# A change to a kernel

A Trainium2 kernel in Tile for eight cores. Each change is traced through the code before it is run; then its result is given, and at the end why.

## The inputs

From the reference program:

~~~python
D_MODEL = 2048
BATCH = 1
SEQ = 256
DEPTH = 1
D_MIX = D_MODEL
D_CONV = D_MIX // 2
CONV_GROUPS = 16
CONV_WIDTH = 3
D_MLSTM = D_MIX - D_CONV
MLSTM_HEADS = 4
MLSTM_HEAD_DIM = D_MLSTM // MLSTM_HEADS
MLSTM_CHUNK = 64
N_KEYS = 128
N_EXPERTS = N_KEYS * N_KEYS
PEER_HEADS = 8
PEER_TOPK = 16
D_KEY = 256
PEER_BLOCK = 128
EPS = 1e-6
D_IN_PROJ = 3 * D_CONV + 4 * D_MLSTM + 2 * MLSTM_HEADS
kernel_name = "hymba_conv_mlstm_peer_layer"
_drawn_inputs = setup_float32
def setup_float32(seed: int = 0) -> dict:
    key = jax.random.key(0)
    ks = jax.random.split(key, 16)
    f32 = jnp.float32
    nrm = lambda k, shape, s: jax.random.normal(k, shape, f32) * s
    x = jax.random.normal(ks[0], (BATCH, SEQ, D_MODEL), f32)
    norm_mix_g = 1.0 + nrm(ks[1], (DEPTH, D_MODEL), 0.02)
    w_in = nrm(ks[2], (DEPTH, D_MODEL, D_IN_PROJ), D_MODEL ** -0.5)
    b_igate = nrm(ks[3], (DEPTH, MLSTM_HEADS), 0.1)
    b_fgate = jnp.linspace(3.0, 6.0, MLSTM_HEADS, dtype=f32)[None, :] + nrm(ks[4], (DEPTH, MLSTM_HEADS), 0.1)
    conv_w = nrm(ks[5], (DEPTH, CONV_WIDTH, D_CONV), CONV_WIDTH ** -0.5)
    mlstm_norm_g = 1.0 + nrm(ks[6], (DEPTH, D_MLSTM), 0.02)
    w_out = nrm(ks[7], (DEPTH, D_MIX, D_MODEL), D_MIX ** -0.5)
    norm_ffn_g = 1.0 + nrm(ks[8], (DEPTH, D_MODEL), 0.02)
    w_query = nrm(ks[9], (DEPTH, D_MODEL, PEER_HEADS * D_KEY), D_MODEL ** -0.5)
    sub_keys_1 = nrm(ks[10], (DEPTH, N_KEYS, D_KEY // 2), (D_KEY // 2) ** -0.5)
    sub_keys_2 = nrm(ks[11], (DEPTH, N_KEYS, D_KEY // 2), (D_KEY // 2) ** -0.5)
    expert_u = nrm(ks[12], (DEPTH, N_EXPERTS, D_MODEL), D_MODEL ** -0.5)
    expert_v = nrm(ks[13], (DEPTH, N_EXPERTS, D_MODEL), PEER_HEADS ** -0.5)
    norm_final_g = 1.0 + nrm(ks[14], (D_MODEL,), 0.02)
    return {"x": x, "norm_mix_g": norm_mix_g, "w_in": w_in, "b_igate": b_igate,
            "b_fgate": b_fgate, "conv_w": conv_w, "mlstm_norm_g": mlstm_norm_g,
            "w_out": w_out, "norm_ffn_g": norm_ffn_g, "w_query": w_query,
            "sub_keys_1": sub_keys_1, "sub_keys_2": sub_keys_2, "expert_u": expert_u,
            "expert_v": expert_v, "norm_final_g": norm_final_g}
def setup_float32(seed=0):
    import zlib
    import numpy as np
    out = dict(_drawn_inputs(seed))
    spreads = {}
    factors = {'b_igate': 200.0, 'mlstm_norm_g': 11.384, 'norm_final_g': 21.516, 'norm_ffn_g': 11.915}
    for name, (base, spread) in spreads.items():
        noise = np.random.default_rng([zlib.crc32(name.encode()), seed]).standard_normal(out[name].shape)
        drawn = base * np.exp(spread * noise) if base else spread * noise
        out[name] = __import__('jax').numpy.asarray(drawn.astype(out[name].dtype))
    for name, factor in factors.items():
        out[name] = (out[name] * factor).astype(out[name].dtype)
    return out
def setup_inputs():
    return {k: jnp.asarray(v).astype(jnp.bfloat16) for k, v in setup_float32(0).items()}
~~~

## The kernel

This version passes the check below. Lines that stand in the diff are not repeated here, as marked.

~~~python
# ... lines 1 to 12 stand in the diff
EPS = 1e-6
KB = 1024
def input_shard_spec():
    return {
        "norm_ffn_g": (None, ALL),
        "mlstm_norm_g": (None, ALL),
        "conv_w": (None, None, ALL),
        "b_igate": (None, ("core_a", "core_b")),
        "b_fgate": (None, ("core_a", "core_b")),
        "w_out": (None, None, ALL),
        "w_query": (None, None, ALL),
        "expert_u": (None, ALL, None),
        "expert_v": (None, ALL, None),
    }
# ... lines 27 to 33 stand in the diff
        ps = st.enter_context(tc.psum_pool(name="ps", bufs=8))
# ... lines 35 to 96 stand in the diff
        G.memset(cap[:], 0.0)
        G.affine_select(out=cap[:], in_=cap[:], pattern=[[1, 256]], compare_op=ALU.is_ge, fill=-1e30,
                        base=0, channel_multiplier=-1)
        sel = C.tile([128, 16], BF, name="sel")
        selt = C.tile([128, 16], F32, name="selt")
        V.tensor_reduce(out=selt[:], in_=idf[:].rearrange("p (r a) -> p a r", a=16), op=ALU.add, axis=AX.X)
# ... lines 103 to 123 stand in the diff
        V.scalar_tensor_tensor(out=junk2[:], in0=x[1][:], scalar=1.0, in1=x[1][:], op0=ALU.mult, op1=ALU.mult,
                               accum_out=ss[:, 1:2])
        rs = C.tile([128, 2], F32, name="rs")
        def rsqrt(out, in_, scale, tmp):
            V.tensor_scalar(out=tmp, in0=in_, scalar1=scale, scalar2=EPS, op0=ALU.mult, op1=ALU.add)
            A.activation(tmp, tmp, ACT.Ln)
            A.activation(out, tmp, ACT.Exp, scale=-0.5)
        tmp2 = C.tile([128, 2], F32, name="tmp2")
        rsqrt(rs[:], ss[:], 1.0 / 2048, tmp2[:])
# ... lines 133 to 139 stand in the diff
                for t in range(2):
                    o = j * 256 + t * 128
                    T.matmul(b[:, o:o + 128], lhsT=x[t][:, (k + j) * 128:(k + j + 1) * 128], rhs=dg[:, t], start=True, stop=True)
            b3 = b[:].rearrange("p (j f) -> p j f", j=2)
            if (k // 2) % 2 == 0:
                V.tensor_tensor(out=xnT[:, k:k + 2, :], in0=b3, in1=gmix[:, k:k + 2].unsqueeze(2).broadcast_to([128, 2, 256]), op=ALU.mult)
# ... lines 146 to 165 stand in the diff
            for q in shape[1:]:
                n *= q
            by = (n * mybir.dt.size(dt) + 31) // 32 * 32
            t = R2.tile(list(shape), dt, name=name, offset=noff[0])
# ... lines 170 to 183 stand in the diff
        wg = C.tile([128, 16, 2], BF, name="wg")
        for i in range(2):
            V.tensor_copy(wg[:, :, i:i + 1], wg8[:, :, bass.ds((pv // 2) + 4 * i, 1)])
        gp = bank("gp")
        for k in range(16):
            T.matmul(gp[0:2, 0:256], lhsT=wg[:, k], rhs=xnT[:, k], start=k == 0, stop=k == 15)
        biasf = C.tile([2, 1], F32, name="biasf")
        V.tensor_copy(biasf[:], bias[:])
        gsb = scr("gsb", (2, 256))
        V.tensor_scalar(out=gsb[:], in0=gp[0:2, 0:256], scalar1=biasf[:, 0:1], scalar2=None, op0=ALU.add)
        gb = bank("gb")
# ... lines 195 to 200 stand in the diff
        A.activation(t1[:], t1[:], ACT.Exp, scale=-1.0)
# ... lines 202 to 210 stand in the diff
        V.tensor_tensor_scan(out=Mx[:], data0=av[:], data1=av[:], initial=0.0, op0=ALU.max, op1=ALU.max)
        acol = C.tile([128, 2], F32, name="acol")
        t2 = scr("t2", (128, 128))
        for l in range(2):
            V.scalar_tensor_tensor(out=t2[:], in0=av[:, l * 128:(l + 1) * 128], scalar=1.0, in1=idf[:], op0=ALU.mult,
                                   op1=ALU.mult, accum_out=acol[:, l:l + 1])
        D = scr("D", (128, 384))
        V.scalar_tensor_tensor(out=D[:, 0:256], in0=Mx[:], scalar=acol[:, 0:1], in1=cap[:], op0=ALU.subtract, op1=ALU.min, reverse0=True)
        V.scalar_tensor_tensor(out=D[:, 256:384], in0=Mx[:, 128:256], scalar=acol[:, 1:2], in1=cap[:, 0:128], op0=ALU.subtract, op1=ALU.min, reverse0=True)
        A.activation(D[:], D[:], ACT.Exp)
# ... lines 221 to 286 stand in the diff
        V.scalar_tensor_tensor(out=cy[:], in0=cu[:, 1:257], scalar=cw[:, 1:2], in1=cy[:], op0=ALU.mult, op1=ALU.add)
# ... lines 288 to 359 stand in the diff
        for g in range(4):
            V.max(v16[:, g, 0:8], sc3[:, g])
            V.max_index(x16[:, g, 0:8], v16[:, g, 0:8], sc3[:, g])
            V.match_replace(rep[:, g], v16[:, g, 0:8], sc3[:, g], -3.0e38)
            V.max(v16[:, g, 8:16], rep[:, g])
            V.max_index(x16[:, g, 8:16], v16[:, g, 8:16], rep[:, g])
        xf = C.tile([128, 4, 16], F32, name="xf")
        V.tensor_copy(xf[:], x16[:])
        cand = R3.tile([128, 2, 16, 16], F32, name="cand", offset=2 * KB)
        cand2 = R3.tile([128, 2, 256], F32, name="cand2", offset=4 * KB)
        sc = C.tile([128, 2, 16], F32, name="sc")
        ci = C.tile([128, 2, 16], U32, name="ci")
        for t in range(2):
            V.tensor_tensor(out=cand[:, t], in0=v16[:, 2 * t].unsqueeze(2).broadcast_to([128, 16, 16]),
                            in1=v16[:, 2 * t + 1].unsqueeze(1).broadcast_to([128, 16, 16]), op=ALU.add)
            cf = cand[:, t].rearrange("p a b -> p (a b)")
            V.max(sc[:, t, 0:8], cf)
            V.max_index(ci[:, t, 0:8], sc[:, t, 0:8], cf)
            V.match_replace(cand2[:, t], sc[:, t, 0:8], cf, -3.0e38)
# ... lines 379 to 384 stand in the diff
        V.tensor_scalar(out=ab[:, :, 1], in0=ci[:], scalar1=15, scalar2=None, op0=ALU.bitwise_and)
        V.tensor_copy(abf[:], ab[:])
        eq = [R3.tile([128, 16, 16], F32, name=f"eq{i}", offset=(6 + i) * KB) for i in range(2)]
        for t in range(2):
            for i in range(2):
                e = eq[i]
# ... lines 391 to 416 stand in the diff
            for u in range(4):
# ... lines 418 to 447 stand in the diff
        gfin = R3.tile([16, 2048], BF, name="gfin", offset=0)
        S.dma_start(out=gfin[:], in_=ins["norm_final_g"][:].unsqueeze(0).broadcast_to([16, 2048]))
        for t in range(2):
            z = RU.tile([16, 4, 512], F32, name=f"z{t}", offset=0)
            Fo = RU.tile([16, 2048], BF, name=f"Fo{t}", offset=(8 + 4 * t) * KB)
            F = R2.tile([128, 2048], BF, name=f"F{t}", offset=4 * t * KB)
            zs = C.tile([16, 4], F32, name=f"zs{t}")
            for d in range(4):
                n = (t * 4 + d) % 4
                b = bank("yp")
                for i in range(16):
                    T.matmul(b[:], lhsT=act[:, i, t * 128:(t + 1) * 128], rhs=vv[d][:, i], start=i == 0, stop=i == 15)
                Y = R2.tile([128, 512], BF, name=f"Y{t}{d}", offset=8448 + n * KB)
                V.tensor_copy(Y[:, 0:256], b[:, 0:256])
                A.activation(Y[:, 256:512], b[:, 256:512], ACT.Copy)
# ... lines 463 to 473 stand in the diff
            rsqrt(zr[:], zr[:], 1.0 / 2048, zt[:])
            V.tensor_scalar(out=Fo[:, 0:1024], in0=z[:, 0:2].rearrange("p a b -> p (a b)"), scalar1=zr[:, 0:1], scalar2=None, op0=ALU.mult)
            A.activation(Fo[:, 1024:2048], z[:, 2:4].rearrange("p a b -> p (a b)"), ACT.Copy, scale=zr[:, 0:1])
            tile_mesh_allgather_device(tc, F[:], Fo[:], "R a c -> S (R a) c", replica_groups=RG, stream="c")
            S.dma_start(out=outs[0][0, t * 128:(t + 1) * 128, :], in_=F[:])
~~~

## The check

Each version is built for the chip and then run in the instruction-level simulator with its race detector on. The run must end, and the outputs must be finite and agree with the reference within bounds. A version can fail by a data race, a semaphore race, a deadlock, NaN or inf, wrong values, a read of memory that it has not written, or a refusal by the build. The simulator fills memory that was never written with NaN and refuses most reads of bytes that still belong to an earlier tile. Tile gives a tile its slot at its first write; tiles of one tag take their slots in the order in which the code first writes them, while other ready work may be reordered; a deadlock over slots is found when the kernel is built.

## Change 1, to the kernel above

~~~diff
--- before.py
+++ after.py
@@ -1,12 +1,12 @@
 from concourse import mybir, bass
 from concourse.kernels.custom_comms.mesh import tile_mesh_allgather_device, tile_mesh_alltoall_device
+from contextlib import ExitStack
 RG = [list(range(8))]
 ALL = ("core_a", "core_b", "hbm")
 F32 = mybir.dt.float32
 BF = mybir.dt.bfloat16
 H = mybir.dt.float16
 U32 = mybir.dt.uint32
-I32 = mybir.dt.int32
 ACT = mybir.ActivationFunctionType
 ALU = mybir.AluOpType
 AX = mybir.AxisListType
@@ -27,7 +27,9 @@
 def kernel(tc, ins, outs):
     nc = tc.nc
     V, A, G, T, S = nc.vector, nc.scalar, nc.gpsimd, nc.tensor, nc.sync
-    from contextlib import ExitStack
+    def after(inst, first, sync):
+        cls = mybir.DependencyClass.Sync if sync else mybir.DependencyClass.NoSync
+        tc.add_manual_dep(inst.ins, first.ins.name, mybir.DependencyInfo(cls, mybir.DependencyReason.DATA), reason="order")
     with ExitStack() as st:
         pool = lambda n, **k: st.enter_context(tc.sbuf_pool(name=n, bufs=1, **k))
         UTp, RV, RU, R2, R3, RWO, RWQ, C = [pool(n) for n in ("UT", "RV", "RU", "R2", "R3", "RWO", "RWQ", "C")]
@@ -35,62 +37,54 @@
         def bank(name, tag="m", bufs=6):
             return ps.tile([128, 512], F32, name=name, tag=tag, bufs=bufs)
         pid = S.partition_id()
-        hd = pid // 2
         x_in = ins["x"][0]
-        x = [RV.tile([128, 2048], BF, name=f"x{t}", offset=(44 + 4 * t) * KB) for t in range(2)]
+        x = [RV.tile([128, 2048], BF, name=f"x{t}", offset=(30 + 4 * t) * KB) for t in range(2)]
         for t in range(2):
             S.dma_start(out=x[t][:], in_=x_in[t * 128:(t + 1) * 128, :])
         w_in = ins["w_in"][0].rearrange("(k p) c -> p k c", p=128)
-        def wgrp(name, off, ncol, at):
-            t = RV.tile([128, 16, ncol], BF, name=name, offset=at * KB)
-            S.dma_start(out=t[:], in_=w_in[:, :, bass.ds(off, ncol)])
+        wg8 = RV.tile([128, 16, 8], BF, name="wg8", offset=28 * KB)
+        S.dma_start(out=wg8[:], in_=w_in[:, :, 7168:7176])
+        def wgrp(name, off, at):
+            t = RV.tile([128, 16, 128], BF, name=name, offset=at * KB)
+            S.dma_start(out=t[:], in_=w_in[:, :, bass.ds(pid * 128 + off, 128)])
             return t
-        wq = wgrp("wq", hd * 256 + 3072, 256, 0)
-        wk = wgrp("wk", hd * 256 + 4096, 256, 8)
-        wg8 = RV.tile([128, 16, 8], BF, name="wg8", offset=40 * KB)
-        S.dma_start(out=wg8[:], in_=w_in[:, :, 7168:7176])
-        oth = hd * 256 + ((pid + 1) % 2) * 128
-        wv0 = wgrp("wv0", pid * 128 + 5120, 128, 16)
-        wv1 = wgrp("wv1", oth + 5120, 128, 20)
-        wo = wgrp("wo", pid * 128 + 6144, 128, 36)
-        wcx = wgrp("wcx", pid * 128, 128, 24)
-        wcc = wgrp("wcc", pid * 128 + 2048, 128, 32)
-        wcb = wgrp("wcb", pid * 128 + 1024, 128, 28)
-        rows = C.tile([32, 128], BF, name="rows")
-        A.dma_start(out=rows[0:16, :], in_=ins["norm_mix_g"][0].rearrange("(k p) -> k p", p=128))
-        A.dma_start(out=rows[16:18, :], in_=ins["norm_ffn_g"][0].rearrange("(k p) -> k p", p=128))
-        A.dma_start(out=rows[18:19, :], in_=ins["mlstm_norm_g"][:, :])
-        A.dma_start(out=rows[19:22, :], in_=ins["conv_w"][0])
-        bias = C.tile([2, 1], BF, name="bias")
-        A.dma_start(out=bias[0:1, :], in_=ins["b_igate"][:, :])
-        A.dma_start(out=bias[1:2, :], in_=ins["b_fgate"][:, :])
-        sk = C.tile([128, 2, 128], BF, name="sk")
-        A.dma_start(out=sk[:, 0], in_=ins["sub_keys_1"][0])
-        A.dma_start(out=sk[:, 1], in_=ins["sub_keys_2"][0])
+        wq = wgrp("wq", 3072, 0)
+        wk = wgrp("wk", 4096, 4)
+        wv = wgrp("wv", 5120, 8)
+        wo = wgrp("wo", 6144, 12)
+        wcx = wgrp("wcx", 0, 16)
+        wcc = wgrp("wcc", 2048, 20)
+        wcb = wgrp("wcb", 1024, 24)
         xown = C.tile([128, 2, 256], BF, name="xown")
         S.dma_start(out=xown[:], in_=x_in.rearrange("(t p) c -> p t c", p=128)[:, :, bass.ds(pid * 256, 256)])
         wout = RWO.tile([128, 16, 256], BF, name="wout", offset=0)
         S.dma_start(out=wout[:], in_=ins["w_out"][0].rearrange("(k p) c -> p k c", p=128))
         wqry = RWQ.tile([128, 16, 256], BF, name="wqry", offset=0)
         S.dma_start(out=wqry[:], in_=ins["w_query"][0].rearrange("(k p) c -> p k c", p=128))
-        ut = [UTp.tile([128, 16, 128], BF, name=f"ut{e}") for e in range(16)]
-        un = []
-        for e in range(16):
-            t = RU.tile([128, 2048], BF, name=f"un{e}", offset=(e % 4) * 4 * KB)
-            S.dma_start(out=t[:], in_=ins["expert_u"][0, e * 128:(e + 1) * 128, :])
-            un.append(t)
+        rows = C.tile([32, 128], BF, name="rows")
+        G.dma_start(out=rows[0:16, :], in_=ins["norm_mix_g"][0].rearrange("(k p) -> k p", p=128))
+        G.dma_start(out=rows[16:18, :], in_=ins["norm_ffn_g"][0].rearrange("(k p) -> k p", p=128))
+        G.dma_start(out=rows[18:19, :], in_=ins["mlstm_norm_g"][:, :])
+        G.dma_start(out=rows[19:22, :], in_=ins["conv_w"][0])
+        bias = C.tile([2, 1], BF, name="bias")
+        G.dma_start(out=bias[0:1, :], in_=ins["b_igate"][:, :])
+        G.dma_start(out=bias[1:2, :], in_=ins["b_fgate"][:, :])
+        sk = C.tile([128, 2, 128], BF, name="sk")
+        G.dma_start(out=sk[:, 0], in_=ins["sub_keys_1"][0])
+        G.dma_start(out=sk[:, 1], in_=ins["sub_keys_2"][0])
         idf = C.tile([128, 128], F32, name="idf")
         idb = C.tile([128, 128], BF, name="idb")
-        G.memset(idf[:], 1.0)
-        G.affine_select(out=idf[:], in_=idf[:], pattern=[[-1, 128]], compare_op=ALU.is_equal, fill=0.0,
-                        base=0, channel_multiplier=1)
-        V.tensor_copy(idb[:], idf[:])
         onef = C.tile([128, 128], F32, name="onef")
         oneh = C.tile([128, 128], H, name="oneh")
         oneb = C.tile([128, 128], BF, name="oneb")
-        G.memset(onef[:], 1.0)
-        G.memset(oneh[:], 1.0)
-        G.memset(oneb[:], 1.0)
+        V.memset(onef[:], 1.0)
+        V.memset(oneh[:], 1.0)
+        V.memset(oneb[:], 1.0)
+        warm = C.tile([128, 1], F32, name="warm")
+        A.activation(warm[:], onef[:, 0:1], ACT.Ln)
+        G.affine_select(out=idf[:], in_=onef[:], pattern=[[-1, 128]], compare_op=ALU.is_equal, fill=0.0,
+                        base=0, channel_multiplier=1)
+        V.tensor_copy(idb[:], idf[:])
         iota = C.tile([128, 128], H, name="iota")
         G.iota(iota[:], pattern=[[1, 128]], base=0, channel_multiplier=0, allow_small_or_imprecise_dtypes=True)
         cap = C.tile([128, 256], F32, name="cap")
@@ -103,21 +97,16 @@
         V.tensor_copy(sel[:], selt[:])
         i16 = C.tile([128, 16, 16], F32, name="i16")
         G.iota(i16[:], pattern=[[0, 16], [1, 16]], base=0, channel_multiplier=0, allow_small_or_imprecise_dtypes=True)
-        euler = C.tile([128, 32], F32, name="euler")
-        G.memset(euler[:], 2.718281828459045)
+        wb = bank("wb", "t", 2)
+        for i in range(24):
+            T.matmul(wb[:, 0:128], lhsT=oneb[:], rhs=oneb[:], start=True, stop=True)
         colp = bank("colp", "t", 2)
         col = C.tile([128, 32], F32, name="col")
         colpb = colp[:].bitcast(BF)
         T.transpose(colpb[:, 0:22], rows[0:22, :], idb[0:22, 0:22])
         V.tensor_copy(col[:, 0:22], colpb[:, 0:22])
         gmix, gffn, gml, cw = col[:, 0:16], col[:, 16:18], col[:, 18:19], col[:, 19:22]
-        skT = C.tile([128, 2, 128], BF, name="skT")
-        skp = bank("skp", "t", 2)
-        skpb = skp[:].bitcast(BF)
-        for i in range(2):
-            T.transpose(skpb[:, i * 128:(i + 1) * 128], sk[:, i], idb[:])
-        V.tensor_copy(skT[:], skpb[:, 0:256].rearrange("p (a b) -> p a b", a=2))
-        junk = RV.tile([128, 2048], BF, name="junk", offset=60 * KB)
+        junk = RV.tile([128, 2048], BF, name="junk", offset=46 * KB)
         ss = C.tile([128, 2], F32, name="ss")
         A.activation(junk[:], x[0][:], ACT.Square, accum_out=ss[:, 0:1])
         junk2 = R3.tile([128, 2048], BF, name="junk2", offset=0)
@@ -133,7 +122,7 @@
         dg = C.tile([128, 2, 128], H, name="dg")
         for t in range(2):
             V.tensor_scalar(out=dg[:, t], in0=idf[:], scalar1=rs[:, t:t + 1], scalar2=None, op0=ALU.mult)
-        xnT = RV.tile([128, 16, 256], H, name="xnT", offset=52 * KB)
+        xnT = RV.tile([128, 16, 256], H, name="xnT", offset=38 * KB)
         for k in range(0, 16, 2):
             b = bank(f"xp{k}")
             for j in range(2):
@@ -146,20 +135,13 @@
             else:
                 for j in range(2):
                     A.activation(xnT[:, k + j, :], b3[:, j], ACT.Copy, scale=gmix[:, k + j:k + j + 1])
-        sm = C.tile([128, 2], F32, name="sm")
-        V.tensor_scalar(out=sm[:], in0=rs[:], scalar1=1.0, scalar2=None, op0=ALU.min)
-        ssq = C.tile([128, 2], F32, name="ssq")
-        V.scalar_tensor_tensor(out=ssq[:], in0=sm[:], scalar=EPS, in1=sm[:], op0=ALU.mult, op1=ALU.mult)
-        def bcast_tok(out_tile, colv, nm):
+        def bcast_tok(colv, nm):
             d2 = C.tile([128, 2, 128], F32, name="d2" + nm, tag="d2")
             for t in range(2):
                 V.tensor_scalar(out=d2[:, t], in0=idf[:], scalar1=colv[:, t:t + 1], scalar2=None, op0=ALU.mult)
             b = bank("bc" + nm)
             T.matmul(b[:, 0:256], lhsT=onef[:], rhs=d2[:].rearrange("p a b -> p (a b)"), start=True, stop=True)
-            for o, e in out_tile:
-                e(o, b[:, 0:256])
-        sbc = C.tile([128, 256], F32, name="sbc")
-        bcast_tok([(sbc[:], A.copy)], sm, "s")
+            return b[:, 0:256]
         noff = [0]
         def scr(name, shape=(128, 256), dt=F32):
             n = 1
@@ -170,14 +152,6 @@
             noff[0] += by
             assert noff[0] <= 24832, noff[0]
             return t
-        qT = scr("qT", (128, 2, 256), H)
-        kT = scr("kT", (128, 2, 256), H)
-        for w, dst, scale in ((wq, qT, 1.0), (wk, kT, 1.0 / 16)):
-            b = bank("qk")
-            for h in range(2):
-                for k in range(16):
-                    T.matmul(b[:, h * 256:(h + 1) * 256], lhsT=w[:, k, h * 128:(h + 1) * 128], rhs=xnT[:, k], start=k == 0, stop=k == 15)
-            A.activation(dst[:], b[:].rearrange("p (h f) -> p h f", h=2), ACT.Copy, scale=scale)
         selr = scr("selr", (2, 2, 128))
         V.tensor_copy(selr[:], idf[0:2, 0:2].unsqueeze(2).broadcast_to([2, 2, 128]))
         pv = V.partition_id()
@@ -195,6 +169,25 @@
         for i in range(2):
             T.matmul(gb[:, i * 256:(i + 1) * 256], lhsT=selr[:, i], rhs=gsb[:], start=True, stop=True)
         ib, fb = gb[:, 0:256], gb[:, 256:512]
+        def proj(w, b, o):
+            for k in range(16):
+                T.matmul(b[:, o:o + 256], lhsT=w[:, k], rhs=xnT[:, k], start=k == 0, stop=k == 15)
+        qk = RV.tile([128, 2, 256], H, name="qk", offset=29 * KB)
+        qkp = bank("qkp")
+        proj(wq, qkp, 0)
+        proj(wk, qkp, 256)
+        A.activation(qk[:, 0], qkp[:, 0:256], ACT.Copy)
+        V.tensor_scalar(out=qk[:, 1], in0=qkp[:, 256:512], scalar1=1.0 / 16, scalar2=None, op0=ALU.mult)
+        QK = RV.tile([128, 8, 512], H, name="QK", offset=50 * KB)
+        tile_mesh_allgather_device(tc, QK[:], qk[:].rearrange("p a b -> p (a b)"), "R p f -> S p R f", replica_groups=RG, stream="a")
+        vp = bank("vp")
+        for l in range(2):
+            for k in range(16):
+                T.matmul(vp[:, l * 128:(l + 1) * 128], lhsT=xnT[:, k, l * 128:(l + 1) * 128], rhs=wv[:, k], start=k == 0, stop=k == 15)
+        vs = scr("vs", (128, 2, 128), H)
+        A.activation(vs[:], vp[:, 0:256].rearrange("p (l f) -> p l f", l=2), ACT.Copy)
+        VG = RV.tile([128, 8, 256], H, name="VG", offset=58 * KB)
+        tile_mesh_allgather_device(tc, VG[:], vs[:].rearrange("p a b -> p (a b)"), "R p f -> S p R f", replica_groups=RG, stream="b")
         lf = scr("lf")
         t1 = scr("t1")
         A.activation(t1[:], fb, ACT.Abs)
@@ -202,9 +195,7 @@
         A.activation(t1[:], t1[:], ACT.Ln, bias=1.0)
         V.scalar_tensor_tensor(out=lf[:], in0=fb, scalar=0.0, in1=t1[:], op0=ALU.min, op1=ALU.subtract)
         Bc = scr("Bc")
-        one2 = scr("one2")
-        G.memset(one2[:], 1.0)
-        V.tensor_tensor_scan(out=Bc[:], data0=one2[:], data1=lf[:], initial=0.0, op0=ALU.mult, op1=ALU.add)
+        V.tensor_tensor_scan(out=Bc[:], data0=onef[:, 0:1].broadcast_to([128, 256]), data1=lf[:], initial=0.0, op0=ALU.mult, op1=ALU.add)
         av = scr("av")
         V.tensor_tensor(out=av[:], in0=ib, in1=Bc[:], op=ALU.subtract)
         Mx = scr("Mx")
@@ -221,66 +212,57 @@
         em = scr("em")
         V.tensor_tensor(out=em[:], in0=Bc[:], in1=Mx[:], op=ALU.add)
         A.activation(em[:], em[:], ACT.Exp, scale=-1.0)
+        op_ = bank("op")
+        proj(wo, op_, 0)
+        sg = scr("sg")
+        V.tensor_scalar(out=sg[:], in0=op_[:, 0:256], scalar1=-1.0, scalar2=40.0, op0=ALU.mult, op1=ALU.min)
+        A.activation(sg[:], sg[:], ACT.Exp)
+        A.activation(sg[:], sg[:], ACT.Ln, bias=1.0)
+        qks = scr("qks", (128, 2, 512), H)
+        V.tensor_copy(qks[:], QK[:, bass.ds((pv // 2) * 2, 2), :])
+        vo = scr("vo", (128, 1, 256), H)
+        V.tensor_copy(vo[:], VG[:, bass.ds((pv // 2) * 2 + (pv + 1) % 2, 1), :])
         sp = bank("sp")
         for l in range(2):
             o = 256 if l else 0
             n = 128 if l else 256
             for h in range(2):
-                T.matmul(sp[:, o:o + n], lhsT=kT[:, h, l * 128:(l + 1) * 128], rhs=qT[:, h, l * 128:256], start=h == 0, stop=h == 1)
+                T.matmul(sp[:, o:o + n], lhsT=qks[:, h, 256 + l * 128:256 + (l + 1) * 128], rhs=qks[:, h, l * 128:256], start=h == 0, stop=h == 1)
         SD = scr("SD", (128, 384), H)
         V.tensor_tensor(out=SD[:], in0=sp[:, 0:384], in1=D[:], op=ALU.mult)
-        vp = bank("vp")
-        for l in range(2):
-            for i, w in enumerate((wv0, wv1)):
-                o = l * 256 + i * 128
-                for k in range(16):
-                    T.matmul(vp[:, o:o + 128], lhsT=xnT[:, k, l * 128:(l + 1) * 128], rhs=w[:, k], start=k == 0, stop=k == 15)
-        vs = scr("vs", (128, 2, 256), H)
-        A.activation(vs[:], vp[:].rearrange("p (l f) -> p l f", l=2), ACT.Copy)
-        op_ = bank("op")
-        for k in range(16):
-            T.matmul(op_[:, 0:256], lhsT=wo[:, k], rhs=xnT[:, k], start=k == 0, stop=k == 15)
-        sg = scr("sg")
-        V.tensor_scalar(out=sg[:], in0=op_[:, 0:256], scalar1=-1.0, scalar2=80.0, op0=ALU.mult, op1=ALU.min)
-        A.activation(sg[:], sg[:], ACT.Exp)
-        V.tensor_scalar(out=sg[:], in0=sg[:], scalar1=1.0, scalar2=None, op0=ALU.add)
         hp = bank("hp")
         for v in range(2):
-            T.matmul(hp[:, v * 256:(v + 1) * 256], lhsT=vs[:, 0, v * 128:(v + 1) * 128], rhs=SD[:, 0:256], start=True, stop=False)
-            T.matmul(hp[:, v * 256 + 128:(v + 1) * 256], lhsT=vs[:, 1, v * 128:(v + 1) * 128], rhs=SD[:, 256:384], start=False, stop=True)
+            w0, w1 = (vs[:, 0], vs[:, 1]) if v == 0 else (vo[:, 0, 0:128], vo[:, 0, 128:256])
+            T.matmul(hp[:, v * 256:(v + 1) * 256], lhsT=w0, rhs=SD[:, 0:256], start=True, stop=False)
+            T.matmul(hp[:, v * 256 + 128:(v + 1) * 256], lhsT=w1, rhs=SD[:, 256:384], start=False, stop=True)
         np_ = bank("np")
         T.matmul(np_[:, 0:256], lhsT=oneh[:], rhs=SD[:, 0:256], start=True, stop=False)
         T.matmul(np_[:, 128:256], lhsT=oneh[:], rhs=SD[:, 256:384], start=False, stop=True)
         den = scr("den")
         V.scalar_tensor_tensor(out=den[:], in0=np_[:, 0:256], scalar=-1.0, in1=em[:], op0=ALU.mult, op1=ALU.max)
         V.tensor_tensor(out=den[:], in0=np_[:, 0:256], in1=den[:], op=ALU.max)
-        rden = scr("rden")
-        V.reciprocal(rden[:], den[:])
+        V.tensor_scalar(out=den[:], in0=den[:], scalar1=1e12, scalar2=1e-3, op0=ALU.min, op1=ALU.mult)
+        V.tensor_tensor(out=den[:], in0=den[:], in1=den[:], op=ALU.mult)
         sq = scr("sq", (128, 2, 256), BF)
         A.activation(sq[:], hp[:].rearrange("p (v f) -> p v f", v=2), ACT.Square)
         mp = bank("mp")
         for v in range(2):
             T.matmul(mp[:, 0:256], lhsT=oneb[:], rhs=sq[:, v], start=v == 0, stop=v == 1)
         fs = scr("fs")
-        V.scalar_tensor_tensor(out=fs[:], in0=mp[:, 0:256], scalar=1.0 / 256, in1=rden[:], op0=ALU.mult, op1=ALU.mult)
-        V.tensor_tensor(out=fs[:], in0=fs[:], in1=rden[:], op=ALU.mult)
-        V.tensor_scalar(out=fs[:], in0=fs[:], scalar1=EPS, scalar2=None, op0=ALU.add)
+        V.scalar_tensor_tensor(out=fs[:], in0=mp[:, 0:256], scalar=1.0 / 256, in1=den[:], op0=ALU.mult, op1=ALU.add)
         A.activation(fs[:], fs[:], ACT.Ln)
-        A.activation(fs[:], fs[:], ACT.Exp, scale=-0.5)
-        rsg = scr("rsg")
-        V.reciprocal(rsg[:], sg[:])
-        V.tensor_tensor(out=rsg[:], in0=rsg[:], in1=rden[:], op=ALU.mult)
-        V.tensor_tensor(out=fs[:], in0=fs[:], in1=rsg[:], op=ALU.mult)
+        V.scalar_tensor_tensor(out=fs[:], in0=fs[:], scalar=-0.5, in1=sg[:], op0=ALU.mult, op1=ALU.subtract)
+        A.activation(fs[:], fs[:], ACT.Exp)
         mT = C.tile([128, 256], H, name="mT")
         V.scalar_tensor_tensor(out=mT[:], in0=hp[:, 0:256], scalar=gml, in1=fs[:], op0=ALU.mult, op1=ALU.mult)
         cxp, ccp = bank("cxp"), bank("cxp")
-        for w, b in ((wcx, cxp[:, 0:256]), (wcc, cxp[:, 256:512]), (wcb, ccp[:, 0:256])):
-            for k in range(16):
-                T.matmul(b, lhsT=w[:, k], rhs=xnT[:, k], start=k == 0, stop=k == 15)
+        proj(wcx, cxp, 0)
+        proj(wcc, cxp, 256)
+        proj(wcb, ccp, 0)
         cx = scr("cx")
         A.copy(cx[:], cxp[:, 0:256])
         cu = scr("cu", (128, 258))
-        G.memset(cu[:, 0:2], 0.0)
+        V.memset(cu[:, 0:2], 0.0)
         V.tensor_tensor(out=cu[:, 2:258], in0=cxp[:, 256:512], in1=cx[:], op=ALU.mult)
         cy = scr("cy")
         V.tensor_scalar(out=cy[:], in0=cu[:, 0:256], scalar1=cw[:, 0:1], scalar2=None, op0=ALU.mult)
@@ -288,72 +270,90 @@
         V.scalar_tensor_tensor(out=cy[:], in0=cu[:, 2:258], scalar=cw[:, 2:3], in1=cy[:], op0=ALU.mult, op1=ALU.add)
         cT = C.tile([128, 256], H, name="cT")
         V.tensor_tensor(out=cT[:], in0=ccp[:, 0:256], in1=cy[:], op=ALU.mult)
-        vv = []
-        vin = ins["expert_v"][0].rearrange("(e p) c -> p e c", p=128)
-        for d in range(4):
-            t = RV.tile([128, 16, 512], BF, name=f"vv{d}", offset=d * 16 * KB)
-            S.dma_start(out=t[:], in_=vin[:, :, d * 512:(d + 1) * 512])
-            vv.append(t)
+        sm = C.tile([128, 2], F32, name="sm")
+        V.tensor_scalar(out=sm[:], in0=rs[:], scalar1=1.0, scalar2=None, op0=ALU.min)
+        ssq = C.tile([128, 2], F32, name="ssq")
+        V.scalar_tensor_tensor(out=ssq[:], in0=sm[:], scalar=EPS, in1=sm[:], op0=ALU.mult, op1=ALU.mult)
+        sbc = C.tile([128, 256], F32, name="sbc")
+        A.copy(sbc[:], bcast_tok(sm, "s"))
+        skT = C.tile([128, 2, 128], BF, name="skT")
+        skp = bank("skp", "t", 2)
+        skpb = skp[:].bitcast(BF)
+        for i in range(2):
+            T.transpose(skpb[:, i * 128:(i + 1) * 128], sk[:, i], idb[:])
+        V.tensor_copy(skT[:], skpb[:, 0:256].rearrange("p (a b) -> p a b", a=2))
         A1 = R3.tile([128, 16, 256], H, name="A1", offset=0)
         tile_mesh_allgather_device(tc, A1[:, 0:8], cT[:], "R p f -> S p R f", replica_groups=RG, stream="a")
         tile_mesh_allgather_device(tc, A1[:, 8:16], mT[:], "R p f -> S p R f", replica_groups=RG, stream="b")
-        xm = bank("xm")
+        xm = [bank(f"xm{c}") for c in range(2)]
         for c in range(2):
-            for k in range(16):
-                T.matmul(xm[:, c * 256:(c + 1) * 256], lhsT=wout[:, k, c * 128:(c + 1) * 128], rhs=A1[:, k], start=k == 0, stop=False)
             for t in range(2):
-                T.matmul(xm[:, c * 256 + t * 128:c * 256 + (t + 1) * 128], lhsT=xown[:, t, c * 128:(c + 1) * 128], rhs=idb[:], start=False, stop=t == 1)
+                T.matmul(xm[c][:, t * 128:(t + 1) * 128], lhsT=xown[:, t, c * 128:(c + 1) * 128], rhs=idb[:], start=t == 0, stop=False)
+            for k in range(8):
+                T.matmul(xm[c][:, 0:256], lhsT=wout[:, k, c * 128:(c + 1) * 128], rhs=A1[:, k], start=False, stop=False)
         x2 = R2.tile([128, 2, 256], F32, name="x2", offset=16640)
-        A.copy(x2[:], xm[:].rearrange("p (c f) -> p c f", c=2))
-        x2s = R2.tile([128, 2, 256], F32, name="x2s", offset=18688)
-        V.tensor_tensor(out=x2s[:], in0=xm[:].rearrange("p (c f) -> p c f", c=2), in1=sbc[:].unsqueeze(1).broadcast_to([128, 2, 256]), op=ALU.mult)
-        pay = C.tile([128, 516], H, name="pay")
-        x2q = R2.tile([128, 2, 256], BF, name="x2q", offset=22784)
-        A.activation(x2q[:], x2s[:], ACT.Square)
+        x2s = R2.tile([128, 2, 256], F32, name="x2s", offset=16640 + 2048)
+        x2q = R2.tile([128, 2, 256], BF, name="x2q", offset=16640 + 4096)
+        A2 = [R2.tile([128, 8, 260], H, name=f"A2{c}", offset=c * 4160) for c in range(2)]
+        e1 = None
         for c in range(2):
-            V.tensor_scalar(out=pay[:, c * 256:(c + 1) * 256], in0=x2s[:, c], scalar1=gffn[:, c:c + 1], scalar2=None, op0=ALU.mult)
-        s2p = bank("s2p")
-        for t in range(2):
-            for c in range(2):
-                T.matmul(s2p[:, t:t + 1], lhsT=x2q[:, c, t * 128:(t + 1) * 128], rhs=oneb[:, 0:1], start=c == 0, stop=c == 1)
-        V.tensor_copy(pay[:, 512:516].bitcast(F32), s2p[:, 0:2])
-        A2 = R2.tile([128, 8, 516], H, name="A2", offset=0)
-        tile_mesh_allgather_device(tc, A2[:].bitcast(U32), pay[:].bitcast(U32), "R p f -> S p R f", replica_groups=RG, stream="a")
-        xt = bank("xt")
-        for t in range(2):
-            for c in range(2):
-                T.transpose(xt[:, t * 256 + c * 128:t * 256 + (c + 1) * 128], x2[:, c, t * 128:(t + 1) * 128], idf[:])
-        x2t = R2.tile([128, 2, 256], F32, name="x2t", offset=20736)
-        A.copy(x2t[:], xt[:].rearrange("p (t f) -> p t f", t=2))
-        x2tok = RWO.tile([32, 8, 256], F32, name="x2tok", offset=0)
-        for t in range(2):
-            tile_mesh_alltoall_device(tc, x2tok[t * 16:(t + 1) * 16], x2t[:, t], "R (S a) c -> S a R c", replica_groups=RG, stream="c")
-        def a2(k):
-            return A2[:, k // 2, (k % 2) * 256:(k % 2) * 256 + 256]
+            for k in range(8, 16):
+                mm = T.matmul(xm[c][:, 0:256], lhsT=wout[:, k, c * 128:(c + 1) * 128], rhs=A1[:, k], start=False, stop=k == 15)
+                e1 = e1 or mm
+            pay = C.tile([128, 260], H, name=f"pay{c}")
+            V.tensor_tensor(out=x2s[:, c], in0=xm[c][:, 0:256], in1=sbc[:], op=ALU.mult)
+            A.copy(x2[:, c], xm[c][:, 0:256])
+            A.activation(x2q[:, c], x2s[:, c], ACT.Square)
+            V.tensor_scalar(out=pay[:, 0:256], in0=x2s[:, c], scalar1=gffn[:, c:c + 1], scalar2=None, op0=ALU.mult)
+            s2p = bank("s2p")
+            for t in range(2):
+                T.matmul(s2p[:, t:t + 1], lhsT=x2q[:, c, t * 128:(t + 1) * 128], rhs=oneb[:, 0:1], start=True, stop=True)
+            V.tensor_copy(pay[:, 256:260].bitcast(F32), s2p[:, 0:2])
+            tile_mesh_allgather_device(tc, A2[c][:].bitcast(U32), pay[:].bitcast(U32), "R p f -> S p R f", replica_groups=RG, stream="ab"[c])
+        qp = [bank(f"qp{h}") for h in range(2)]
+        q0 = None
+        for c in range(2):
+            for h in range(2):
+                for r in range(8):
+                    mm = T.matmul(qp[h][:, 0:256], lhsT=wqry[:, 2 * r + c, h * 128:(h + 1) * 128], rhs=A2[c][:, r, 0:256],
+                                  start=c == 0 and r == 0, stop=c == 1 and r == 7)
+            q0 = mm
+        ssr = C.tile([128, 2, 2], F32, name="ssr")
+        for c in range(2):
+            V.tensor_reduce(out=ssr[:, c], in_=A2[c][:, :, 256:260].bitcast(F32).rearrange("p r t -> p t r"), op=ALU.add, axis=AX.X)
         ss2 = C.tile([128, 2], F32, name="ss2")
-        V.tensor_reduce(out=ss2[:], in_=A2[:, :, 512:516].bitcast(F32).rearrange("p r t -> p t r"), op=ALU.add, axis=AX.X)
-        V.scalar_tensor_tensor(out=ss2[:], in0=ss2[:], scalar=1.0 / 2048, in1=ssq[:], op0=ALU.mult, op1=ALU.add)
+        V.tensor_tensor(out=ss2[:], in0=ssr[:, 0], in1=ssr[:, 1], op=ALU.add)
+        e2 = V.scalar_tensor_tensor(out=ss2[:], in0=ss2[:], scalar=1.0 / 2048, in1=ssq[:], op0=ALU.mult, op1=ALU.add)
         r2 = C.tile([128, 2], F32, name="r2")
         A.activation(ss2[:], ss2[:], ACT.Ln)
         A.activation(r2[:], ss2[:], ACT.Exp, scale=-0.5)
-        rbc = R2.tile([128, 256], F32, name="rbc", offset=16640 + 7168)
+        rbc = R2.tile([128, 256], F32, name="rbc", offset=16640 + 5120)
         rbh = C.tile([128, 256], H, name="rbh")
-        bcast_tok([(rbh[:], V.tensor_copy), (rbc[:], A.copy)], r2, "r")
-        qp = bank("qp")
+        rb = bcast_tok(r2, "r")
+        V.tensor_copy(rbh[:], rb)
+        A.copy(rbc[:], rb)
+        q2T = R3.tile([128, 2, 256], H, name="q2T", offset=6 * KB)
         for h in range(2):
-            for k in range(16):
-                T.matmul(qp[:, h * 256:(h + 1) * 256], lhsT=wqry[:, k, h * 128:(h + 1) * 128], rhs=a2(k), start=k == 0, stop=k == 15)
-        q2T = R3.tile([128, 2, 256], H, name="q2T", offset=6 * KB)
-        V.tensor_tensor(out=q2T[:], in0=qp[:].rearrange("p (h f) -> p h f", h=2), in1=rbc[:].unsqueeze(1).broadcast_to([128, 2, 256]), op=ALU.mult)
+            V.tensor_tensor(out=q2T[:, h], in0=qp[h][:, 0:256], in1=rbc[:], op=ALU.mult)
         xn2 = R2.tile([128, 16, 256], H, name="xn2", offset=8448)
-        for r in range(8):
-            V.tensor_tensor(out=xn2[:, 2 * r:2 * r + 2], in0=A2[:, r, 0:512].rearrange("p (c f) -> p c f", c=2),
-                            in1=rbh[:].unsqueeze(1).broadcast_to([128, 2, 256]), op=ALU.mult)
+        for c in range(2):
+            for r in range(0, 8, 2):
+                V.tensor_tensor(out=xn2[:, c * 8 + r:c * 8 + r + 2], in0=A2[c][:, r:r + 2, 0:256],
+                                in1=rbh[:].unsqueeze(1).broadcast_to([128, 2, 256]), op=ALU.mult)
         scp = bank("scp")
         sc3 = scp[:].rearrange("p (g n) -> p g n", g=4)
         for t in range(2):
             for h in range(2):
                 T.matmul(sc3[:, 2 * t + h], lhsT=q2T[:, h, t * 128:(t + 1) * 128], rhs=skT[:, h], start=True, stop=True)
+        xt = bank("xt")
+        for t in range(2):
+            for c in range(2):
+                T.transpose(xt[:, t * 256 + c * 128:t * 256 + (c + 1) * 128], x2[:, c, t * 128:(t + 1) * 128], idf[:])
+        x2t = RV.tile([128, 2, 256], BF, name="x2t", offset=62 * KB)
+        A.copy(x2t[:], xt[:].rearrange("p (t f) -> p t f", t=2))
+        x2tok = [RWO.tile([16, 8, 256], BF, name=f"x2tok{t}", offset=4 * KB * t) for t in range(2)]
+        for t in range(2):
+            tile_mesh_alltoall_device(tc, x2tok[t][:], x2t[:, t], "R (S a) c -> S a R c", replica_groups=RG, stream="c")
         rep = R3.tile([128, 4, 128], F32, name="rep", offset=0)
         v16 = C.tile([128, 4, 16], F32, name="v16")
         x16 = C.tile([128, 4, 16], U32, name="x16")
@@ -379,6 +379,10 @@
             V.max(sc[:, t, 8:16], cand2[:, t])
             V.max_index(ci[:, t, 8:16], sc[:, t, 8:16], cand2[:, t])
         D3 = C.tile([128, 2, 3, 16], F32, name="D3")
+        se = C.tile([128, 2, 16], F32, name="se")
+        V.tensor_tensor(out=se[:], in0=sc[:], in1=sc[:, :, 0:1].broadcast_to([128, 2, 16]), op=ALU.subtract)
+        ge = C.tile([128, 2, 16], F32, name="ge")
+        A.activation(ge[:], se[:], ACT.Exp)
         ab = C.tile([128, 2, 2, 16], U32, name="ab")
         abf = C.tile([128, 2, 2, 16], F32, name="abf")
         V.tensor_scalar(out=ab[:, :, 0], in0=ci[:], scalar1=4, scalar2=None, op0=ALU.logical_shift_right)
@@ -391,26 +395,74 @@
                 V.tensor_tensor(out=e[:], in0=i16[:], in1=abf[:, t, i].unsqueeze(2).broadcast_to([128, 16, 16]), op=ALU.is_equal)
                 V.tensor_tensor(out=e[:], in0=e[:], in1=xf[:, 2 * t + i].unsqueeze(1).broadcast_to([128, 16, 16]), op=ALU.mult)
                 V.tensor_reduce(out=D3[:, t, i], in_=e[:], op=ALU.add, axis=AX.X)
-        se = C.tile([128, 2, 16], F32, name="se")
-        V.tensor_tensor(out=se[:], in0=sc[:], in1=sc[:, :, 0:1].broadcast_to([128, 2, 16]), op=ALU.subtract)
-        ge = C.tile([128, 2, 16], F32, name="ge")
-        G.tensor_tensor(out=ge[:], in0=euler[:].rearrange("p (t k) -> p t k", t=2), in1=se[:], op=ALU.pow)
         gz = C.tile([128, 2], F32, name="gz")
         V.tensor_reduce(out=gz[:], in_=ge[:], op=ALU.add, axis=AX.X)
         V.reciprocal(gz[:], gz[:])
         V.tensor_tensor(out=D3[:, :, 2], in0=ge[:], in1=gz[:].unsqueeze(2).broadcast_to([128, 2, 16]), op=ALU.mult)
+        ut = [UTp.tile([128, 16, 128], BF, name=f"ut{e}") for e in range(16)]
+        un, und = [], []
+        for e in range(16):
+            t = RU.tile([128, 2048], BF, name=f"un{e}", offset=(e % 4) * 4 * KB)
+            i = S.dma_start(out=t[:], in_=ins["expert_u"][0, e * 128:(e + 1) * 128, :])
+            if 1 <= e < 4:
+                after(i, e1, True)
+            if e >= 4:
+                after(i, e2, True)
+            un.append(t)
+            und.append(i)
+        act = R2.tile([128, 16, 256], H, name="act", offset=16640)
+        apm = []
+        def act_pair(e):
+            for ee in (e, e + 1):
+                for h in range(2):
+                    b = bank("up", "t", 2)
+                    bb = b[:].bitcast(BF)
+                    for k in range(8):
+                        T.transpose(bb[:, k * 128:(k + 1) * 128], un[ee][:, (h * 8 + k) * 128:(h * 8 + k + 1) * 128], idb[:])
+                    o = ut[ee][:, h * 8:(h + 1) * 8].rearrange("p k e -> p (k e)")
+                    if ee < 4 and h == 0:
+                        V.tensor_copy(o, bb)
+                    else:
+                        A.activation(o, bb, ACT.Copy)
+            b = bank("ap")
+            for j in range(2):
+                for c in range(2):
+                    for r in range(8):
+                        mm = T.matmul(b[:, j * 256:(j + 1) * 256], lhsT=ut[e + j][:, 2 * r + c], rhs=xn2[:, c * 8 + r],
+                                      start=c == 0 and r == 0, stop=c == 1 and r == 7)
+                apm.append(mm)
+            A.activation(act[:, e:e + 2], b[:].rearrange("p (j f) -> p j f", j=2), ACT.Gelu)
+        for e in range(0, 6, 2):
+            act_pair(e)
         T3 = R3.tile([16, 3, 256], H, name="T3", offset=0)
         for f in range(3):
             b = bank("t3")
             for t in range(2):
-                T.transpose(b[0:16, t * 128:(t + 1) * 128], D3[:, t, f], idf[:])
+                after(T.transpose(b[0:16, t * 128:(t + 1) * 128], D3[:, t, f], idf[:]), apm[-1], False)
             V.tensor_copy(T3[:, f], b[0:16, 0:256])
         P3 = C.tile([128, 3, 32], H, name="P3")
         tile_mesh_alltoall_device(tc, P3[:], T3[:], "R k f (S t) -> S (R k) f t", replica_groups=RG, stream="a")
         P3f = C.tile([128, 3, 32], F32, name="P3f")
-        V.tensor_copy(P3f[:], P3[:])
+        e3 = V.tensor_copy(P3f[:], P3[:])
+        vv, vd = [], []
+        vin = ins["expert_v"][0].rearrange("(e p) c -> p e c", p=128)
+        for d in range(4):
+            t = RV.tile([128, 16, 512], BF, name=f"vv{d}", offset=d * 16 * KB)
+            for g in range(4):
+                i = S.dma_start(out=t[:, 4 * g:4 * g + 4], in_=vin[:, 4 * g:4 * g + 4, d * 512:(d + 1) * 512])
+                n = len(vd)
+                if n == 0:
+                    after(i, e2, True)
+                elif n < 8:
+                    after(i, vd[n - 1], True)
+                else:
+                    after(i, vd[n - 2], True)
+                    if n == 8:
+                        after(i, e3, True)
+                vd.append(i)
+            vv.append(t)
         Gs = R3.tile([128, 128, 32], H, name="Gs", offset=0)
-        for j in range(8):
+        def dense(j):
             ob = R2.tile([128, 4, 128], H, name=f"ob{j}", offset=(j % 4) * 2 * KB)
             oa = R2.tile([128, 4, 128], H, name=f"oa{j}", offset=(j % 4) * 2 * KB + KB)
             b = bank("gg")
@@ -418,30 +470,16 @@
                 tk = 4 * j + u
                 V.tensor_scalar(out=ob[:, u], in0=iota[:], scalar1=P3f[:, 1, tk:tk + 1], scalar2=None, op0=ALU.is_equal)
                 V.tensor_scalar(out=oa[:, u], in0=iota[:], scalar1=P3f[:, 0, tk:tk + 1], scalar2=P3f[:, 2, tk:tk + 1], op0=ALU.is_equal, op1=ALU.mult)
-                T.matmul(b[:, u * 128:(u + 1) * 128], lhsT=ob[:, u], rhs=oa[:, u], start=True, stop=True)
-            dst = Gs[:, :, 4 * j:4 * j + 4]
-            src = b[:].rearrange("p (u i) -> p i u", u=4)
-            A.activation(dst, src, ACT.Copy)
+                mm = T.matmul(b[:, u * 128:(u + 1) * 128], lhsT=ob[:, u], rhs=oa[:, u], start=True, stop=True)
+                after(mm, apm[-1], False)
+            A.activation(Gs[:, :, 4 * j:4 * j + 4], b[:].rearrange("p (u i) -> p i u", u=4), ACT.Copy)
+        act_pair(6)
+        for n in range(4):
+            act_pair(8 + 2 * n)
+            dense(2 * n)
+            dense(2 * n + 1)
         Gr = RWQ.tile([128, 8, 16, 32], H, name="Gr", offset=0)
         tile_mesh_alltoall_device(tc, Gr[:].rearrange("p r i t -> p r (i t)"), Gs[:].rearrange("p (s i) t -> p s (i t)", s=8), replica_groups=RG, stream="a")
-        for e in range(16):
-            for h in range(2):
-                b = bank("up", "t", 2)
-                bb = b[:].bitcast(BF)
-                for k in range(8):
-                    T.transpose(bb[:, k * 128:(k + 1) * 128], un[e][:, (h * 8 + k) * 128:(h * 8 + k + 1) * 128], idb[:])
-                o = ut[e][:, h * 8:(h + 1) * 8].rearrange("p k e -> p (k e)")
-                if (2 * e + h) % 3 == 2:
-                    A.activation(o, bb, ACT.Copy)
-                else:
-                    V.tensor_copy(o, bb)
-        act = R2.tile([128, 16, 256], H, name="act", offset=16640)
-        for e in range(0, 16, 2):
-            b = bank("ap")
-            for j in range(2):
-                for k in range(16):
-                    T.matmul(b[:, j * 256:(j + 1) * 256], lhsT=ut[e + j][:, k], rhs=xn2[:, k], start=k == 0, stop=k == 15)
-            A.activation(act[:, e:e + 2], b[:].rearrange("p (j f) -> p j f", j=2), ACT.Gelu)
         for i in range(16):
             V.tensor_tensor(out=act[:, i].rearrange("p (r t) -> p r t", r=8), in0=act[:, i].rearrange("p (r t) -> p r t", r=8),
                             in1=Gr[:, :, i], op=ALU.mult)
@@ -463,11 +501,11 @@
                 YR = R2.tile([128, 512], BF, name=f"YR{t}{d}", offset=8448 + (4 + n) * KB)
                 tile_mesh_alltoall_device(tc, YR[:], Y[:], "R (S a) c -> S (R a) c", replica_groups=RG, stream="ab"[d % 2])
                 zb = bank("zb")
-                T.matmul(zb[0:16, :], lhsT=idf[0:32, t * 16:(t + 1) * 16], rhs=x2tok[:, 2 * d:2 * d + 2].rearrange("p a b -> p (a b)"), start=True, stop=False)
-                T.matmul(zb[0:16, :], lhsT=sel[:], rhs=YR[:], start=False, stop=True)
+                T.matmul(zb[0:16, :], lhsT=sel[:], rhs=YR[:], start=True, stop=True)
+                V.tensor_tensor(out=z[:, d], in0=zb[0:16, :], in1=x2tok[t][:, 2 * d:2 * d + 2].rearrange("p a b -> p (a b)"), op=ALU.add)
                 zj = R3.tile([16, 512], BF, name=f"zj{t}{d}", offset=(4 + d) * KB)
-                A.activation(zj[:], zb[0:16, :], ACT.Square, accum_out=zs[:, d:d + 1])
-                V.tensor_tensor(out=z[:, d], in0=zb[0:16, :], in1=gfin[:, d * 512:(d + 1) * 512], op=ALU.mult)
+                A.activation(zj[:], z[:, d], ACT.Square, accum_out=zs[:, d:d + 1])
+                V.tensor_tensor(out=z[:, d], in0=z[:, d], in1=gfin[:, d * 512:(d + 1) * 512], op=ALU.mult)
             zr = C.tile([16, 1], F32, name=f"zr{t}")
             V.tensor_reduce(out=zr[:], in_=zs[:], op=ALU.add, axis=AX.X)
             zt = C.tile([16, 1], F32, name=f"zt{t}")
~~~

### Trace

1. The hunks, in the diff's order.
- `ExitStack` import moved, `I32` dropped, `after()` added over `tc.add_manual_dep`.
- RV is re-laid: weights 128 columns each at 0..28 KB, `wg8` 28, `x` 30..38; small loads move to the G queue.
- `idf` is made from `onef`; `warm`, and `wb` (tag "t") with 24 matmuls, are new; `euler` goes; `skT` moves down.
- `junk` at 46 KB, `xnT` at 38 KB; `bcast_tok` returns its bank.
- `qk`/`QK` and `vs`/`VG` are gathered on streams "a" and "b", replacing local q, k and v work; `qks` and `vo` are picked by `pv`.
- The scan's ones are a broadcast; gate and norm algebra is rewritten.
- `xm`, `A2`, `pay`, `qp` split by c; `x2t`/`x2tok` become BF.
- `ge` uses Exp; `un` loads, `T3` transposes, `dense`, `vv` quarter loads carry manual edges.
- The tail adds `x2tok` on V.

2. RV bytes. `wcb` ends at 28 KB; `wg8` takes 16*8*2 = 256 bytes; `qk` takes 1 KB at 29; `x` 30..38; `xnT` 16*256*2 = 8 KB at 38..46; `junk` 46..50; `QK` 8*512*2 = 8 KB at 50..58; `VG` 4 KB at 58..62; `x2t` 1 KB at 62. No two of these overlap. Peers therefore write `QK` and `VG` into bytes with no earlier tile.

3. Does the gather give the right halves of a head? Core `pv` computes columns pv*128..+128 of q and k. Head `pv // 2` is cores 2*(pv//2) and the next. `qks` copies those two entries, 512 wide: 0:256 is q, 256:512 is k/16. For core 5 that is entries 4 and 5. The `sp` matmul takes `qks[:, h, 256 + l * 128:...]` as k and `l * 128:256` as q, widths 256 and 128, matching `sp[:, 0:384]`. `vo` takes entry 4+(6%2) = 4, the other half for core 5; its 256 columns are (l f), so 0:128 is l=0. Correct.

4. Scratch total in R2: selr 1024, gsb 1024, vs 512, lf, t1, Bc, av, Mx 5120, t2 512, D 1536, em 1024, sg 1024, qks 2048, vo 512, SD 768, den, sq, fs 3072, cx 1024, cu 1056, cy 1024 give 21280, under the asserted 24832.

5. Does the new norm algebra hold? Old: h/den * rsqrt(mean(h²)/den² + 1e-6). New: `den` becomes (1e-3*den)², added to mean(h²), then exp(-0.5 ln - ln(1+e^-o)). That is the same expression. Can Ln meet inf? `em` can be huge, but the min at 1e12 bounds the square at 1e18; `sg` is bounded by e^40. Can Ln meet 0? `Mx` starts its max at 0.0. If no `av` exceeds 0, `Mx` is 0 and `em` is exp(-Bc) with Bc ≤ 0, at least 1. If some `av` does, its D entry is 1 and that column of `hp` holds a real product, so mean(h²) is not zero. Finite.

6. PSUM groups. `xm[c]`: the t=0 matmul has start=True on columns 0:128; t=1 has start=False on 128:256. By the Trainium skill's PSUM page, `first_mm` clears the whole bank's bits and a matmul without it overwrites where the bit is clear. So t=1 overwrites, and the k loop adds to both. `qp[0]` and `qp[1]` interleave but sit in separate banks. In `hp` the v=0 pair completes before v=1's start. In `s2p` both columns are single matmuls.

7. Slots of tag "m", six. Around the new part: xm0, xm1, s2p, s2p, qp0, qp1, then bcr. `bcr` needs a free slot, such as xm0's, freed by `x2` and `x2s`, none of which waits on `qp`. Earlier: gp, gb, qkp, vp, op, sp, then hp, np, mp and so on take slots as they come free, such as gp's and gb's (freed by `av`); each is freed by work not needing the newcomer. Tag "t": wb, colp, skp, then the `up` banks of `act_pair`; `wb` has no reader, so its last matmul frees it. No cycle.

8. A2 layout: 8*260*2 = 4160 bytes, second at 4160, ending 8320 below `xn2` at 8448. `pay` 256:260 viewed as F32 is two sums; U32 views are 130 wide. `wqry[:, 2 * r + c]` pairs with rank r, half c; `xn2[:, c*8+r]` pairs with `ut[..][:, 2r+c]`. Both consistent. `x2q` ends at 21760 and `rbc` starts there.

9. Do manual edges make a ring? `un1..3` wait for `e1`, a matmul of the xm phase; `un4..15` for `e2`, which needs only A2. `un4` also needs `un0` released by `act_pair(0)`, `un15` needs `un11` from `act_pair(10)`. `act_pair(10)` runs with dense 2 and 3 around it, which need `P3f`; `P3f` needs T3, ordered after the pair at e=4, which needs only `un0..un5`. `vv` number 8 waits for `e3`, that copy of `P3`; the others wait for earlier `vv` loads. Everything points backwards. If S kept strict program order, would a blocked `un` hold the P3 exchange? Work that is not ready may be passed, and the issuing queue of the exchange is not printed; no ring follows from the lines.

10. Reuse of memory by late tiles. `vv3` covers 48..64 KB, over QK, VG and `x2t`; the slot waits for their readers, the exchange of `x2t` included. `act` at 16640 covers x2, x2s, x2q, rbc; `xt`, which reads `x2`, precedes it. `x2tok` takes RWO after `wout`'s last matmul. `T3`, `Gs` and `eq` follow `rep`, `q2T` and `cand` in order. `ob`/`oa` follow the A2 readers. All are tracked overlaps.

11. Operands. `V.tensor_tensor(out=z..., in0=zb, in1=x2tok)` has one PSUM input. `x2tok[t]` is [16, 8, 256], two ranks flatten to 512. `V.memset` serves fp16 and bf16 in SBUF. The scan reads `onef` with step 0, written at the start. `rows[0:22]` is all written. The G engine touches no PSUM. Exp on `se` ≤ 0 is within (0, 1].

12. Values. The residual rounded to BF before the final norm costs about 2^-9 relative, similar to the BF output; Y is already BF. The router still runs from F32 `x2s` through fp16, as earlier.

13. Weighing. The riskiest new access is the `pv`-selected read of `QK`, filled by peers; it closes on the virgin 50..58 KB range and the gather's tracked write before `V.tensor_copy(qks[:], ...)`. The manual edges are next, and all point backwards. No fault follows; a pass is expected, with the unseen exchange code and the edges as remaining doubt.

Verdict before the run: it passes the check (chance of passing: 75 in 100).

### Result

The version passed the check.

## Why change 1 passed

A near version deadlocked:

~~~text
concourse.bass_interp.DeadlockException: Deadlock detected!
Tile YR01_1695 (needed by I-1697, InstRemoteDMABroadcastHostgenTriggerAnt from custom_comms/mesh.py::135) is waiting for a slot of tag 'offset=13568 bytes=1024 bufs=1 align_bytes=32' of pool 'R2' (bufs=1); live tiles on the bytes of that tag's free slots: xn2_696.
If tiles on the same bytes must be live at the same time, give one of them other bytes, for example with offset= or a larger ring window.
Core 0, ins I-803, InstMatmult from kernel.py::407 deadlocked waiting for instruction I-1112, InstMatmult from kernel.py::459 to start in instruction I-803
[cut]
~~~

From that version to this one (the hunks that bear on the fault; one other is left out):

~~~diff
--- before.py
+++ after.py
@@ -400,15 +400,4 @@
         V.reciprocal(gz[:], gz[:])
         V.tensor_tensor(out=D3[:, :, 2], in0=ge[:], in1=gz[:].unsqueeze(2).broadcast_to([128, 2, 16]), op=ALU.mult)
-        T3 = R3.tile([16, 3, 256], H, name="T3", offset=0)
-        t3m = []
-        for f in range(3):
-            b = bank("t3")
-            for t in range(2):
-                t3m.append(T.transpose(b[0:16, t * 128:(t + 1) * 128], D3[:, t, f], idf[:]))
-            V.tensor_copy(T3[:, f], b[0:16, 0:256])
-        P3 = C.tile([128, 3, 32], H, name="P3")
-        tile_mesh_alltoall_device(tc, P3[:], T3[:], "R k f (S t) -> S (R k) f t", replica_groups=RG, stream="a")
-        P3f = C.tile([128, 3, 32], F32, name="P3f")
-        e3 = V.tensor_copy(P3f[:], P3[:])
         ut = [UTp.tile([128, 16, 128], BF, name=f"ut{e}") for e in range(16)]
         un, und = [], []
@@ -422,24 +411,7 @@
             un.append(t)
             und.append(i)
-        vv, vd = [], []
-        vin = ins["expert_v"][0].rearrange("(e p) c -> p e c", p=128)
-        for d in range(4):
-            t = RV.tile([128, 16, 512], BF, name=f"vv{d}", offset=d * 16 * KB)
-            for g in range(4):
-                i = S.dma_start(out=t[:, 4 * g:4 * g + 4], in_=vin[:, 4 * g:4 * g + 4, d * 512:(d + 1) * 512])
-                n = len(vd)
-                if n == 0:
-                    after(i, e2, True)
-                elif n < 8:
-                    after(i, vd[n - 1], True)
-                else:
-                    after(i, vd[n - 2], True)
-                    if n == 8:
-                        after(i, e3, True)
-                vd.append(i)
-            vv.append(t)
         act = R2.tile([128, 16, 256], H, name="act", offset=16640)
         apm = []
-        for e in range(0, 16, 2):
+        def act_pair(e):
             for ee in (e, e + 1):
                 for h in range(2):
@@ -461,8 +433,35 @@
                 apm.append(mm)
             A.activation(act[:, e:e + 2], b[:].rearrange("p (j f) -> p j f", j=2), ACT.Gelu)
-        for m in t3m:
-            after(m, apm[5], False)
+        for e in range(0, 6, 2):
+            act_pair(e)
+        T3 = R3.tile([16, 3, 256], H, name="T3", offset=0)
+        for f in range(3):
+            b = bank("t3")
+            for t in range(2):
+                after(T.transpose(b[0:16, t * 128:(t + 1) * 128], D3[:, t, f], idf[:]), apm[-1], False)
+            V.tensor_copy(T3[:, f], b[0:16, 0:256])
+        P3 = C.tile([128, 3, 32], H, name="P3")
+        tile_mesh_alltoall_device(tc, P3[:], T3[:], "R k f (S t) -> S (R k) f t", replica_groups=RG, stream="a")
+        P3f = C.tile([128, 3, 32], F32, name="P3f")
+        e3 = V.tensor_copy(P3f[:], P3[:])
+        vv, vd = [], []
+        vin = ins["expert_v"][0].rearrange("(e p) c -> p e c", p=128)
+        for d in range(4):
+            t = RV.tile([128, 16, 512], BF, name=f"vv{d}", offset=d * 16 * KB)
+            for g in range(4):
+                i = S.dma_start(out=t[:, 4 * g:4 * g + 4], in_=vin[:, 4 * g:4 * g + 4, d * 512:(d + 1) * 512])
+                n = len(vd)
+                if n == 0:
+                    after(i, e2, True)
+                elif n < 8:
+                    after(i, vd[n - 1], True)
+                else:
+                    after(i, vd[n - 2], True)
+                    if n == 8:
+                        after(i, e3, True)
+                vd.append(i)
+            vv.append(t)
         Gs = R3.tile([128, 128, 32], H, name="Gs", offset=0)
-        for j in range(8):
+        def dense(j):
             ob = R2.tile([128, 4, 128], H, name=f"ob{j}", offset=(j % 4) * 2 * KB)
             oa = R2.tile([128, 4, 128], H, name=f"oa{j}", offset=(j % 4) * 2 * KB + KB)
~~~

The place most exposed is the manual edge that holds the `T3` transposes until the Gelu-input matmuls of the third pair have started. `bank("t3")` and `bank("ap")` share tag "m" of six banks, and tiles of one tag are first written in code order. The section on the check states that rule. An edge from the transpose that first writes a t3 bank to an ap matmul is therefore safe only if the ap bank is first written earlier in the code. Here `for e in range(0, 6, 2): act_pair(e)` runs first, so `apm[-1]` is the sixth entry, and `bank("t3")` and the transposes come afterwards.

The near version wrote the `T3` block before the whole `for e in range(0, 16, 2)` loop, then added `after(m, apm[5], False)`. Its t3 banks had to be written before any ap bank, yet the transposes waited for a matmul into a later ap bank. The message names the pair: I-803, a matmul instruction at the transposes' line, waits for I-1112, a matmul at the act line, to start. The only act matmul that the printed lines make those transposes wait for is `apm[5]`.

The `YR01` line is a consequence. `8448 + (4 + 1) * KB` is 13568, inside `xn2`'s 8448 to 16640, and `xn2` stays live because the ap matmuls that read it never finish.

On a chip. No chip run of this version is shown, and a pass in the simulator leaves that open.

The trace in hindsight. The forecast was right. Step 9 decided it: the transposes' edge points to the pair at e=4, which needs no `un` tile past `un5`, and it precedes them in the code. The step weighed edges, data, the release of the `un` tiles and the program order of S. It did not test the shared tag "m" of `bank("t3")` and `bank("ap")`, whose first-write order makes the near version's edge fatal.

Step 9 is false in "the others wait for earlier `vv` loads": number 0 has `after(i, e2, True)` and waits for no `vv` load. The ring argument survives, since `e2` is earlier too. Step 9 also has `e2` need only A2, but `e2` reads `ssq` as well, which is made earlier from `rs`. It puts dense 2 and 3 around `act_pair(10)`, but both follow it. Step 1 is false in listing `qp` as split by c: `qp` has one bank for each h, and both values of c accumulate into it, as step 6 treats it.

The recounts in steps 2, 4 and 8 hold. Step 9 left the exchange's issuing queue open because its code is not printed; the pass settles that no deadlock arises from it at build or in simulation.

To carry over. When a manual edge makes an instruction wait for another, check that the awaited one stands earlier in the code wherever both write tiles of one tag, because first writes of that tag follow code order.
